# A change to a kernel

A Trainium2 kernel in raw Bass. Each change is traced through the code before it is run; then its result is given, and at the end why.

## The inputs

From the reference program:

~~~python
D_MODEL = 2048
BATCH = 1
SEQ = 256
DEPTH = 2
N_MIXERS = 2
RMS_EPS = 1e-6
LN_EPS = 1e-5
CONV_WIDTH = 31
DA_HEADS = 8
DA_HEAD_DIM = D_MODEL // (2 * DA_HEADS)
DA_V_DIM = 2 * DA_HEAD_DIM
ROPE_THETA = 500000.0
ROT_DIM = DA_HEAD_DIM // 4
Q_BLOCK = 128
D_FF = 5504
FFN_CONV_WIDTH = 3
N_CONF = (DEPTH + 1) // 2
N_ATTN = DEPTH // 2
kernel_name = "hybrid_conformer_diffattn_convffn"
_drawn_inputs = setup_inputs
def setup_inputs(seed: int = 0) -> dict:
    key = jax.random.key(seed)
    ks = jax.random.split(key, 32)
    f32 = jnp.float32
    D, F = D_MODEL, D_FF
    def nrm(k, shape, scale):
        return jax.random.normal(k, shape, f32) * scale
    x = jax.random.normal(ks[0], (BATCH, SEQ, D), f32)
    positions = jnp.broadcast_to(jnp.arange(SEQ, dtype=jnp.int32)[None, :], (BATCH, SEQ))
    return {
        "x": x,
        "positions": positions,
        "norm_mix": 1.0 + nrm(ks[1], (DEPTH, D), 0.01),
        "norm_ffn": 1.0 + nrm(ks[2], (DEPTH, D), 0.01),
        "norm_final": 1.0 + nrm(ks[3], (D,), 0.01),
        "conv_w_in": nrm(ks[4], (N_CONF, D, 2 * D), D ** -0.5),
        "conv_b_in": nrm(ks[5], (N_CONF, 2 * D), 0.01),
        "conv_dw": nrm(ks[6], (N_CONF, CONV_WIDTH, D), CONV_WIDTH ** -0.5),
        "conv_dw_b": nrm(ks[7], (N_CONF, D), 0.01),
        "conv_ln_g": 1.0 + nrm(ks[8], (N_CONF, D), 0.01),
        "conv_ln_b": nrm(ks[9], (N_CONF, D), 0.01),
        "conv_w_out": nrm(ks[10], (N_CONF, D, D), D ** -0.5),
        "conv_b_out": nrm(ks[11], (N_CONF, D), 0.01),
        "attn_w_qkv": nrm(ks[12], (N_ATTN, D, 2 * DA_HEADS * DA_HEAD_DIM * 2 + DA_HEADS * DA_V_DIM), D ** -0.5),
        "attn_lq1": nrm(ks[13], (N_ATTN, DA_HEAD_DIM), 0.1),
        "attn_lk1": nrm(ks[14], (N_ATTN, DA_HEAD_DIM), 0.1),
        "attn_lq2": nrm(ks[15], (N_ATTN, DA_HEAD_DIM), 0.1),
        "attn_lk2": nrm(ks[16], (N_ATTN, DA_HEAD_DIM), 0.1),
        "attn_subln_g": 1.0 + nrm(ks[17], (N_ATTN, DA_V_DIM), 0.01),
        "attn_w_o": nrm(ks[18], (N_ATTN, DA_HEADS * DA_V_DIM, D), (DA_HEADS * DA_V_DIM) ** -0.5),
        "ffn_w_gate": nrm(ks[19], (DEPTH, D, F), D ** -0.5),
        "ffn_w_up": nrm(ks[20], (DEPTH, D, F), D ** -0.5),
        "ffn_dw": nrm(ks[21], (DEPTH, FFN_CONV_WIDTH, F), FFN_CONV_WIDTH ** -0.5),
        "ffn_dw_b": nrm(ks[22], (DEPTH, F), 0.01),
        "ffn_w_down": nrm(ks[23], (DEPTH, F, D), F ** -0.5),
    }
def setup_inputs(seed=0):
    import zlib
    import numpy as np
    out = dict(_drawn_inputs(seed))
    spreads = {}
    factors = {'norm_mix': 5.653,
     'norm_ffn': 6.009,
     'norm_final': 34.613,
     'conv_b_in': 5.719,
     'conv_ln_g': 5.95,
     'conv_ln_b': 5.543,
     'conv_b_out': 9.286,
     'attn_lq1': 64.0,
     'attn_lk1': 51.52,
     'attn_subln_g': 64.0,
     'ffn_dw_b': 8.0,
     'conv_dw_b': 6.0,
     'attn_lq2': 5.556,
     'attn_lk2': 6.058}
    for name, (base, spread) in spreads.items():
        noise = np.random.default_rng([zlib.crc32(name.encode()), seed]).standard_normal(out[name].shape)
        drawn = base * np.exp(spread * noise) if base else spread * noise
        out[name] = __import__('jax').numpy.asarray(drawn.astype(out[name].dtype))
    for name, factor in factors.items():
        out[name] = (out[name] * factor).astype(out[name].dtype)
    return out
~~~

## The kernel

This version passes the check below. Parts that the changes do not touch are left out, as marked.

~~~python
from contextlib import ExitStack
import numpy as np
import concourse.bass as bass
from concourse import mybir
P = 128
F32 = mybir.dt.float32
F32R = mybir.dt.float32r
I32 = mybir.dt.int32
ALU = mybir.AluOpType
ACT = mybir.ActivationFunctionType
AX = mybir.AxisListType
HEADS = 8
# ... lines 13 to 17 left out
STAGES = 4
PIECES = 4
BANKS = 4
BLOCK_TILES = 16
PI_INT = int("3243F6A8885A308D313198A2E03707344A4093822299F31D0082EFA98EC4E6C89", 16)
def two_pi_pieces(scale_log2, count=5, bits=13):
# ... lines 24 to 36 left out
    forward, inverse, kernel = [np.ones(n)], [np.ones(n) / n], [np.ones(n)]
# ... lines 38 to 46 left out
    forward, inverse, kernel = (np.array(m) for m in (forward, inverse, kernel))
# ... lines 48 to 50 left out
        part = slice(h * m, (h + 1) * m)
# ... lines 52 to 61 left out
        self.engine, self.sem, self.base, self.i, self.per, self.k = engine, sem, 0, 0, 0, 0
    def turn(self, i, per):
        self.i, self.per, self.k = i, per, 0
    def done(self, turns=1):
        assert self.per == self.k, (self.per, self.k)
        self.base += turns * self.per
        self.i, self.per, self.k = 0, 0, 0
    def mark(self, instruction):
        instruction.then_inc(self.sem, 1)
        self.k += 1
        return self.k
    def value(self, k):
        return self.base + self.i * self.per + k
    def wait(self, k=None):
        self.engine.wait_ge(self.sem, self.value(self.k if k is None else k))
def trunk(nc, x_in, positions, norm_mix, norm_ffn, norm_final, conv_w_in, conv_b_in, conv_dw, conv_dw_b,
          conv_ln_g, conv_ln_b, conv_w_out, conv_b_out, attn_w_qkv, attn_lq1, attn_lk1, attn_lq2, attn_lk2,
          attn_subln_g, attn_w_o, ffn_w_gate, ffn_w_up, ffn_dw, ffn_dw_b, ffn_w_down, rope_rows, dft_rows, out):
    _, T, D = x_in.shape
    F = ffn_w_gate.shape[2]
    STACK = conv_dw.shape[0]
    TAPS = STACK // 3 - 1
    FTAPS = ffn_dw.shape[1]
    KD, KF, TB = D // P, F // P, T // P
# ... lines 86 to 88 left out
    SCALE = float(P) ** -0.5
    ROT = 32
    assert T == 256 and TB == 2 and KD == 16 and D == HEADS * 2 * P and F % P == 0 and KF % 2 == 1
    WIDE = 4 * P
    KB = BLOCK_TILES // 4
    CH = D // WIDE
    ND = (KF + KB - 1) // KB
    NB = {"conv_in": KD // KB, "conv_out": KD // KB, "down0": ND, "v": KD // KB, "wo": KD // KB, "down1": ND}
    B, C = {}, {}
# ... lines 98 to 101 left out
        B[name], C[name] = blocks, units
        blocks, units = blocks + nb, units + ncks
    BLOCKS = blocks
    ORDER = {name: [(c, j) for c in range(2 * CH if name == "conv_in" else CH) for j in range(NB[name])] for name in NB}
# ... lines 106 to 113 left out
    def columns(n):
        return [WIDE * min(KB // 2, depth(n) - h) for h in (0, KB // 2)]
    CONSTS = 6
    TAP_TURNS = {6: (0, 1), 7: (2, 3, 4), 8: (5, 6, 7)}
    CORR, n = {}, 0
# ... lines 119 to 127 stand in the diff
    STAT = {name: n for n, name in enumerate(["input", "conv_out", "down0", "wo", "down1"])}
    with ExitStack() as ctx:
        def sb(name, shape, dt=F32, stack=ctx):
            return stack.enter_context(nc.sbuf_tensor("sb_" + name, shape, dt))
        def sem(name):
            return ctx.enter_context(nc.semaphore(name))
        sb("lead", [P, 224])
        stage = sb("stage", [P, STAGES, BLOCK_TILES * P])
        w_hi = sb("w_hi", [P, PIECES, BLOCK_TILES // 2 * P], F32R)
        w_lo = sb("w_lo", [P, PIECES, BLOCK_TILES // 2 * P], F32R)
# ... lines 138 to 143 left out
        ident = sb("ident", [P, P])
# ... lines 145 to 150 left out
        row_scale = sb("row_scale", [P, len(STAT), TB])
        diag_row = sb("diag_row", [P, TB, P])
        corr = sb("corr", [P, BANKS, T])
# ... lines 154 to 158 left out
        par_c = sb("par_c", [P, 2 * KD + 2])
# ... lines 160 to 167 left out
        ln_sum = sb("ln_sum", [P, TB, CH, 6])
        ln_mean = sb("ln_mean", [P, TB, 2])
        ln_root = sb("ln_root", [P, TB])
        sb("edge", [P, 8])
        conv_mem = ExitStack()
        conv_op = sb("conv_op", [P, KD, 2 * T], F32R, stack=conv_mem)
        conv_mem.close()
        conv_mem = ExitStack()
        glu_op = sb("glu_op", [P, TB, 2, WIDE], F32R, stack=conv_mem)
        prod_op = sb("prod_op", [P, TB, 2, 2, WIDE], F32R, stack=conv_mem)
        prod = sb("prod", [P, TB * 2, WIDE], stack=conv_mem)
        in_rows = sb("in_rows", [P, 2, 2, WIDE], stack=conv_mem)
# ... lines 180 to 182 left out
        conv = sb("conv", [P, TB, D], stack=conv_mem)
        prev_op = sb("prev_op", [STACK, WIDE], F32R, stack=conv_mem)
# ... lines 185 to 229 left out
        acc = ctx.enter_context(nc.psum_tensor("acc", [P, BANKS, 2 * T], F32))
        aux = ctx.enter_context(nc.psum_tensor("aux", [P, 4, 2 * T], F32))
        tile_landed = [sem(f"tile_landed{q}") for q in range(2)]
        half_landed = sem("half_landed")
        x_first, first_hi, first_lo, rows_done = map(
# ... lines 235 to 239 left out
        hi_ready, lo_ready, pieces_done = map(sem, ["hi_ready", "lo_ready", "pieces_done"])
        evacuated = sem("evacuated")
        corr_ready = sem("corr_ready")
        gate_ready, gate_acted = sem("gate_ready"), sem("gate_acted")
        value_ready, operand_hi, operand_ready = map(sem, ["value_ready", "operand_hi", "operand_ready"])
        squared, sq_ready, root_ready, diag_row_ready, stat_ready, rms_ready = map(
            sem, ["squared", "sq_ready", "root_ready", "diag_row_ready", "stat_ready", "rms_ready"])
        resid_turned = sem("resid_turned")
        bias_loaded, gain_loaded, gained, const_ready = map(sem, ["bias_loaded", "gain_loaded", "gained", "const_ready"])
        consts_ready = sem("consts_ready")
        par_turned, par_kept = sem("par_turned"), sem("par_kept")
# ... lines 251 to 258 stand in the diff
            sem, ["prod_ready", "prod_high", "prod_split", "inverse_done", "conv_kept"])
        ln_ready, ln_rooted, ln_scaled, ln_turned, ln_silu = map(
            sem, ["ln_ready", "ln_rooted", "ln_scaled", "ln_turned", "ln_silu"])
        qk_ready, scored, biased, exped, prob_ready, prob_turned, prob_kept = map(
            sem, ["qk_ready", "scored", "biased", "exped", "prob_ready", "prob_turned", "prob_kept"])
        o_ready, o_squared, o_summed, o_stat, o_root, o_normed = map(
            sem, ["o_ready", "o_squared", "o_summed", "o_stat", "o_root", "o_normed"])
# ... lines 266 to 280 left out
        gate_t = [corr[:, 2 * b:2 * b + 2, :].rearrange("p a t -> p (a t)") for b in range(TB)]
        value_t = [t[:, :, :].rearrange("p a t -> p (a t)") for t in (summed, scaled)]
        block = ctx.enter_context(nc.Block())
        @block.sync
        def _(sp):
# ... lines 286 to 324 left out
            def load_in_rows(c):
                cols = slice(WIDE * c, WIDE * (c + 1))
# ... lines 327 to 329 left out
            def load_dw_bias(c):
                if c == 0:
                    sp.wait_ge(prod_cleared, 1)
                else:
                    sp.wait_ge(prod_split, 4 * c)
# ... lines 335 to 340 stand in the diff
            load_x(0, 2 * P).then_inc(x_first, 16)
            conv_in_block(0)
# ... lines 343 to 346 left out
            sp.dma_start(rope_c[:, :], rope_rows).then_inc(rope_loaded, 16)
            sp.dma_start(pos_i[:, :], positions[0:1, :].to_broadcast([ROT, T])).then_inc(rope_loaded, 16)
# ... lines 349 to 365 left out
            for at in range(2 * STAGES, len(ORDER["conv_in"])):
                conv_in_block(at)
                if at in (10, 17, 25):
                    load_dw_bias((at - 9) // 8)
                if at in (19, 27):
# ... lines 371 to 378 stand in the diff
            up(B["up0"], 0)
            wide("down0", down_r[0])
            with sp.Fori(0, HEADS) as i:
# ... lines 382 to 439 left out
        def _(act):
            act.dma_start(rows_d[:, :], norm_mix.rearrange("l (c p) -> (l c) p", p=P)).then_inc(par_d_loaded, 16)
            act.dma_start(stage[:, 0, WIDE:2 * WIDE], conv_w_in[0][P:2 * P, D:D + WIDE]).then_inc(tile_landed[1], 16)
            def warm_up(func, at=0):
                nc.scalar.activation(warm[:, at:at + 1], const[:, 0:1], func)
            def hi(i, n, h):
                per, first = n
                size, off = columns(first)[h], h * columns(first)[0]
                if first == 1 and h == 0:
                    act.wait_ge(half_landed, 16)
                elif h == 0 or first < 2:
                    act.wait_ge(landed[first % STAGES], 16 * (per // STAGES * i + first // STAGES + 1))
                if 2 * first + h >= PIECES:
                    act.wait_ge(pieces_done, 2 * per * i + 2 * first + h + 1 - PIECES)
                nc.scalar.activation(w_hi[:, (2 * first + h) % PIECES, 0:size],
                                     stage[:, first % STAGES, off:off + size], ACT.Copy).then_inc(hi_ready, 1)
# ... lines 456 to 471 left out
            def rms_root(n):
                act.wait_ge(sq_ready, n + 1)
                nc.scalar.activation(row_scale[:, n, :], sq_sum[:, n, :], ACT.Sqrt, bias=const[:, 0:1],
                                     scale=1.0 / D).then_inc(root_ready, 1)
# ... lines 476 to 484 left out
                                         accum_out=sq_parts[:, 0, b, q:q + 1]).then_inc(squared, 1)
            def open_gate(c):
# ... lines 487 to 516 stand in the diff
                act.wait_ge(dft_loaded, 16)
                nc.scalar.activation(kern_op[:, :, :], dft_in[0:STACK, 6:8, :], ACT.Copy).then_inc(taps_high, 1)
                nc.scalar.activation(taps_op[:, :], rows_t[:, :], ACT.Copy).then_inc(taps_high, 1)
            def keep_taps(n):
                act.wait_ge(taps_turned, n + 1)
                nc.scalar.activation(tap_rows[0:HALF, n % 2, WIDE * (n // 2):WIDE * (n // 2 + 1)],
                                     aux[0:HALF, n % BANKS, :], ACT.Copy).then_inc(taps_kept, 1)
# ... lines 524 to 534 left out
            for at in range(len(ORDER["conv_in"]) - 1):
# ... lines 536 to 564 left out
                if at == 15:
                    act.wait_ge(angle_abs, 1)
                    nc.scalar.activation(cos_t[:, :], cos_t[:, :], ACT.Sin, bias=const[0:ROT, 2:3],
# ... lines 568 to 598 stand in the diff
                    act.wait_ge(resid_turned, 4 * CH * (n - 1) + k + 1)
                    operand(0, normed[:, k, 0:T], aux[:, f, 0:T], par_d[:, gain * KD + k:gain * KD + k + 1], 0)
            def project(name, gain, ahead=2, norm=None):
                n, ends = STAT[name], ENDS[name]
                for at in range(CH * NB[name]):
                    m = B[name] + at
                    before = ends.get(at - 1)
                    if norm and at % 2 and at < 2 * CH - 1:
                        norm(at // 2 + 1)
                    if before is not None:
                        squares(n, before, C[name])
                    if ahead <= at + 2 and m + 2 < BLOCKS:
                        hi(0, (0, m + 2), 0)
                    if before is not None and gain is not None:
                        norm_hi(n, before, gain)
                    if ahead <= at + 2 and m + 2 < BLOCKS:
                        hi(0, (0, m + 2), 1)
                    if at == CH * NB[name] - 2:
                        warm_up(ACT.Sqrt)
                if gain is not None:
                    squares(n, CH - 1, C[name])
                    norm_hi(n, CH - 1, gain)
                    rms_root(n)
# ... lines 622 to 741 left out
        def _(dve):
            own = Steps(dve, dve_step)
            def lo(i, n, h):
                per, first = n
                size, off = columns(first)[h], h * columns(first)[0]
                dve.wait_ge(hi_ready, 2 * per * i + 2 * first + h + 1)
                slot = (2 * first + h) % PIECES
                nc.vector.tensor_tensor(w_lo[:, slot, 0:size], stage[:, first % STAGES, off:off + size],
                                        w_hi[:, slot, 0:size].bitcast(F32), ALU.subtract).then_inc(lo_ready, 1)
# ... lines 751 to 786 left out
            def lo_tile(q):
# ... lines 788 to 791 left out
                cols = slice(WIDE * q, WIDE * (q + 1))
                nc.vector.tensor_tensor(w_lo[:, 0, cols], stage[:, 0, cols], w_hi[:, 0, cols].bitcast(F32),
                                        ALU.subtract).then_inc(lo_ready if q else first_lo, 1)
            def x_lo(q, part=range(4)):
                for k in [4 * q + f for f in part]:
                    low_part(normed[:, k, :], aux[:, k % BANKS, 0:T], par_d[:, k:k + 1], OPER["x"] + k + 1)
            def keep_gate(c):
                dve.wait_ge(in_rows_loaded, 16 * 2 * (c + 1))
                dve.wait_ge(pieces_done, 2 * (8 * c + 4))
                for b in range(TB):
# ... lines 802 to 840 stand in the diff
                                            ALU.subtract).then_inc(prod_split, 1)
            def keep_params():
                keep(1, par_c[:, :], aux[:, 1, 0:2 * KD + 2])
                nc.vector.tensor_copy(par_d[:, 2 * KD:4 * KD], aux[:, 1, 2 * T - 2 * KD:2 * T])
                dve.wait_ge(par_turned, 3)
                for k in range(FTAPS + 1):
                    ins = nc.vector.tensor_copy(par_f[:, :, k * KF:(k + 1) * KF],
                                                aux[:, 0, k * 2 * KF:(k + 1) * 2 * KF
                                                    ].rearrange("p (l f) -> p l f", l=2))
                ins.then_inc(par_kept, 1)
                dve.wait_ge(par_kept, 3)
# ... lines 852 to 859 stand in the diff
                    src = conv[:, b, WIDE * c:WIDE * (c + 1)]
                nc.vector.bn_stats(ln_sum[:, b, c, :], src).then_inc(conv_measured, 1)
            def taps_lo():
                dve.wait_ge(taps_high, 2)
                nc.vector.tensor_tensor(kern_op[64:STACK, :, :], dft_in[64:STACK, 6:8, :],
                                        kern_op[64:STACK, :, :].bitcast(F32), ALU.subtract).then_inc(taps_ready, 1)
# ... lines 866 to 874 stand in the diff
                lo_tile(q)
            lo(0, (0, 0), 1)
            x_lo(0, [2, 3])
            x_lo(1)
            lo(0, (0, 1), 0)
            lo(0, (0, 1), 1)
            for at in range(len(ORDER["conv_in"]) - 1):
# ... lines 882 to 910 left out
                if at == 6:
                    dve.wait_ge(lam_loaded, 64)
                    own.mark(nc.vector.tensor_tensor(lam_prod[:, :, :], lam_rows[:, 0:2, :], lam_rows[:, 2:4, :], ALU.mult))
                    own.wait()
                    nc.vector.tensor_reduce(lam_sum[:, 0:2], lam_prod[:, :, :], AX.X, ALU.add).then_inc(lam_summed, 1)
                if at == 7:
                    dve.wait_ge(lam_exped, 1)
                    own.mark(nc.vector.tensor_tensor(lam_neg[:, :], lam_exp[:, 1:2], lam_exp[:, 0:1], ALU.subtract))
                    own.wait()
                    own.mark(nc.vector.tensor_scalar(lam_neg[:, :], lam_neg[:, :], LAMBDA_INIT, None, ALU.subtract))
# ... lines 921 to 963 stand in the diff
                    ins = nc.vector.tensor_tensor(resid[:, b, WIDE * c:WIDE * (c + 1)],
                                                  resid[:, b, WIDE * c:WIDE * (c + 1)],
                                                  bias_rows[:, WIDE * c:WIDE * (c + 1)], ALU.add)
                    own.mark(ins)
            def evict(name, c, at):
                dve.wait_ge(pieces_done, 2 * (B[name] + at + 1))
                for b in range(TB):
                    cols = resid[:, b, WIDE * c:WIDE * (c + 1)]
# ... lines 972 to 978 left out
            def regain(c):
                dve.wait_ge(gain_loaded, 16)
                dve.wait_ge(squared, TB * (CH * STAT["down1"] + c + 1))
                for b in range(TB):
                    cols = resid[:, b, WIDE * c:WIDE * (c + 1)]
                    nc.vector.tensor_tensor(cols, cols, gain_rows[:, WIDE * c:WIDE * (c + 1)],
                                            ALU.mult).then_inc(gained, 1)
            def project(name, gain, bias=False, ahead=2, norm=None):
                ends = ENDS[name]
                if bias:
                    own.turn(0, TB * CH)
                for at in range(CH * NB[name]):
                    m = B[name] + at
                    before = ends.get(at - 1)
                    if norm and at % 2 and at < 2 * CH - 1:
                        norm(at // 2 + 1)
                    if ahead <= at + 2 and m + 2 < BLOCKS:
                        lo(0, (0, m + 2), 0)
                    if before is not None and gain is not None:
                        norm_low(name, before, gain)
                    if at in ends and (gain is not None or ends[at] < CH - 1):
                        evict(name, ends[at], at)
                    if ahead <= at + 2 and m + 2 < BLOCKS:
# ... lines 1002 to 1010 stand in the diff
                    row_squares(STAT[name])
                    norm_low(name, CH - 1, gain)
                    row_scales(STAT[name])
            def hidden_low(i, name, e):
                low_part(hidden[:, 2 * i + e, :], acted[:, e, :], 1.0, OPER[name] + 2 * i + e + 1)
# ... lines 1016 to 1236 left out
        def _(pe):
# ... lines 1238 to 1292 left out
            def rows_first(name, end, blocks, operand, tiles):
                c = ORDER[name][end][0]
                first = C[name] + TB * c
                for b in range(TB):
                    bank = (first + b) % BANKS
                    for at in blocks:
                        n = B[name] + at
                        for h in range(2):
# ... lines 1301 to 1303 left out
                            for q in range(columns(n)[h] // WIDE):
                                k = KB * ORDER[name][at][1] + KB // 2 * h + q
                                wide = slice(WIDE * q, WIDE * (q + 1))
                                high, low = operand[:, k, b * P:(b + 1) * P], operand[:, k, T + b * P:T + (b + 1) * P]
                                nc.tensor.matmul(acc[:, bank, :], high, w_hi[:, slot, wide], start=False, stop=False)
                                nc.tensor.matmul(acc[:, bank, :], high, w_lo[:, slot, wide], start=False, stop=False)
                                ins = nc.tensor.matmul(acc[:, bank, :], low, w_hi[:, slot, wide], start=False,
# ... lines 1311 to 1315 left out
            def turn_resid(name, c):
                n = STAT[name]
                pe.wait_ge(evacuated, BANKS + C[name] + TB * (c + 1))
                if c > 0:
                    pe.wait_ge(operand_ready, OPER[name] + 4 * c)
                for f in range(4):
                    k = 4 * c + f
                    for b in range(TB):
# ... lines 1324 to 1331 stand in the diff
                        break
                    wide_block(name, at, operand, tiles, arrivals if c == 0 else (),
                               None if before is None else lambda: turn_resid(name, before), between)
            def stat(n):
                pe.wait_ge(diag_row_ready, TB * n)
                for b in range(TB):
                    ins = nc.tensor.matmul(aux[:, 3, T + b * P:T + (b + 1) * P], ones[:, :], diag_row[:, b, :],
# ... lines 1339 to 1342 left out
            def keep_clock(out, count):
                for _ in range(count):
                    nc.tensor.matmul(out, ones[:, :], ident[:, :], start=True, stop=True)
# ... lines 1346 to 1365 left out
            def turn_params():
# ... lines 1367 to 1371 left out
                for k in range(FTAPS + 1):
                    ins = turn_rows(0, k * 2 * KF, rows_f[:, k, :], 2 * KF)
                ins.then_inc(par_turned, 1)
            def triple(out, stationary, moving, begin, end):
                (s_hi, s_lo), (m_hi, m_lo) = stationary, moving
# ... lines 1377 to 1383 stand in the diff
                elif c < CH - 1:
                    pe.wait_ge(conv_kept, TB * c)
# ... lines 1386 to 1401 stand in the diff
                                     (prod_op[0:ROWS, b, m, 0, :], prod_op[0:ROWS, b, m, 1, :]), m == 0, m == 1)
                    ins.then_inc(inverse_done, 1)
            pe.wait_ge(par_d_loaded, 16)
            nc.tensor.transpose(acc[:, 0, 0:2 * KD], rows_d[:, :], ident[0:2 * KD, 0:2 * KD]).then_inc(par_turned, 1)
# ... lines 1406 to 1413 left out
            for at in range(len(ORDER["conv_in"])):
# ... lines 1415 to 1422 left out
                elif 0 < c < CH - 1 and j == 5:
                    halfway = lambda: inverse(c - 1, aux)
                if at == len(ORDER["conv_in"]) - 1:
                    rows_first("conv_in", at, [at], normed, KD)
                    break
# ... lines 1428 to 1458 stand in the diff
                block_mm(0, 4, B[name] + 1, C[name] + 1, normed, halfway=lambda: stat(STAT[before]))
                for j in range(2, 4):
                    block_mm(0, 4, B[name] + j, C[name] + j, normed)
                with pe.Fori(1, KF // 2) as i:
# ... lines 1463 to 1472 left out
            def scores(i):
                pe.wait_ge(qk_ready, 4 * i)
                for e in range(2):
                    nc.tensor.matmul(aux[:, e, 0:P], qk_t[:, e, 0:P], qk_t[:, 2 + e, 0:P], start=True, stop=True)
                    ins = nc.tensor.matmul(aux[:, e, P:3 * P], qk_t[:, e, P:2 * P], qk_t[:, 2 + e, :], start=True,
# ... lines 1478 to 1584 left out
~~~

## The check

Each version is built for the chip and then run in the instruction-level simulator with its race detector on. The run must end, and the outputs must be finite and agree with the reference within bounds. A version can fail by a data race, a semaphore race, a deadlock, NaN or inf, wrong values, a read of memory that it has not written, or a refusal by the build. The simulator fills memory that was never written with NaN and refuses most reads of bytes that still belong to an earlier tile.

## Change 1, to the kernel above

~~~diff
--- before.py
+++ after.py
@@ -119,9 +119,8 @@
     for name, count in [("up0", 2 * KF), ("qk", 2 * KD), ("v", 0), ("up1", 2 * KF)]:
         CORR[name], n = n, n + count
     GATE = {"up0": 0, "up1": KF}
-    BATCH = 1
     OPER, n = {}, 0
-    for name, count in [("x", KD), ("norm", KD // BATCH), ("conv_out", KD), ("up0", KF), ("down0", KD), ("attn", KD),
+    for name, count in [("x", KD), ("norm", KD + BANKS), ("conv_out", KD), ("up0", KF), ("down0", KD), ("attn", KD),
                         ("wo", KD), ("up1", KF)]:
         OPER[name], n = n, n + count
     OPER["end"] = n
@@ -251,8 +250,8 @@
         x_turned, in_rows_loaded, dft_loaded, taps_loaded = map(
             sem, ["x_turned", "in_rows_loaded", "dft_loaded", "taps_loaded"])
         dft_high, dft_ready, taps_turned, taps_kept = map(sem, ["dft_high", "dft_ready", "taps_turned", "taps_kept"])
-        prev_high, prev_split, prod_cleared, taps_high, taps_ready, dw_bias_loaded, conv_measured = map(
-            sem, ["prev_high", "prev_split", "prod_cleared", "taps_high", "taps_ready", "dw_bias_loaded", "conv_measured"])
+        prev_loaded, prod_cleared, taps_high, taps_ready, dw_bias_loaded, conv_measured = map(
+            sem, ["prev_loaded", "prod_cleared", "taps_high", "taps_ready", "dw_bias_loaded", "conv_measured"])
         gate_opened, glu_ready, glu_high, glu_split, forward_done = map(
             sem, ["gate_opened", "glu_ready", "glu_high", "glu_split", "forward_done"])
         prod_ready, prod_high, prod_split, inverse_done, conv_kept = map(
@@ -335,6 +334,12 @@
                 for b in range(TB):
                     sp.dma_start(prod[HALF:ROWS, 2 * b, :], conv_dw_b[0:1, WIDE * c:WIDE * (c + 1)]
                                  ).then_inc(dw_bias_loaded, 16)
+            def load_prev(c):
+                if c:
+                    sp.wait_ge(forward_done, 4 * c)
+                sp.wait_ge(glu_split, TB * c + 1)
+                for at, part in ((0, 0), (32, 1), (64, 0)):
+                    sp.dma_start(prev_op[at:at + 32, :].bitcast(F32), glu_op[P - 32:P, 0, part, :].bitcast(F32)).then_inc(prev_loaded, 16)
             def load_x(begin, end):
                 return sp.dma_start(resid[:, :, begin:end], x_in[0].rearrange("(b p) d -> p b d", p=P)[:, :, begin:end])
             width = D // X_PARTS
@@ -371,8 +376,11 @@
                     c = 2 + (at - 19) // 8
                     sp.wait_ge(evacuated, BANKS + 4 * (c - 1))
                     load_in_rows(c)
+                if at % 8 == 6:
+                    load_prev(at // 8 - 1)
             load_dw_bias(CH - 1)
             def load_bias():
+                load_prev(CH - 1)
                 sp.wait_ge(pieces_done, 2 * B["conv_out"])
                 sp.dma_start(bias_rows[:, :], conv_b_out[0:1, :].to_broadcast([P, D])).then_inc(bias_loaded, 16)
             wide("conv_out", w_out_r, load_bias)
@@ -487,30 +495,28 @@
                 for b in range(TB):
                     act.wait_ge(evacuated, BANKS + 4 * c + b + 1)
                     nc.scalar.activation(gate_t[b], gate_t[b], ACT.Sigmoid).then_inc(gate_opened, 1)
-            def glu_hi(c):
-                for b in range(TB):
+            def glu_hi(c, rows=range(TB)):
+                for b in rows:
                     act.wait_ge(glu_ready, TB * c + b + 1)
                     if c:
                         act.wait_ge(forward_done, 4 * (c - 1) + 2 * b + 2)
+                        act.wait_ge(prev_loaded, 48 * c)
                     nc.scalar.activation(glu_op[:, b, 0, :], value_t[b], ACT.Copy).then_inc(glu_high, 1)
-                act.wait_ge(glu_ready, TB * c + 1)
-                for at in (0, 64):
-                    nc.scalar.activation(prev_op[at:at + 32, :], value_t[0][P - 32:P, :], ACT.Copy).then_inc(prev_high, 1)
-            def prod_hi(c, b):
+            def prod_hi(c, b, parts=range(2)):
                 if c:
                     if b == 0:
                         act.wait_ge(inverse_done, TB * (c - 1) + 1)
                     else:
                         act.wait_ge(inverse_done, TB * c)
-                for m in range(2):
+                for m in parts:
                     act.wait_ge(prod_ready, 4 * c + 2 * b + m + 1)
                     if b == 0 and m == 0:
                         act.wait_ge(dw_bias_loaded, 16 * TB * (c + 1))
                     nc.scalar.activation(prod_op[0:ROWS, b, m, 0, :], prod[0:ROWS, 2 * b + m, :], ACT.Copy).then_inc(prod_high, 1)
             def keep_conv(c, b, banks, at_bank=0):
                 act.wait_ge(inverse_done, TB * c + b + 1)
-                if (c, b) == (CH - 1, TB - 1):
-                    act.wait_ge(conv_measured, TB * CH)
+                if c == CH - 1:
+                    act.wait_ge(conv_measured, TB * (CH - 1) + TB * b)
                 nc.scalar.activation(conv[:, b, WIDE * c:WIDE * (c + 1)], banks[:, at_bank + b, :], ACT.Copy).then_inc(conv_kept, 1)
             def taps_hi():
                 act.wait_ge(taps_loaded, 16)
@@ -568,31 +574,48 @@
                                          scale=-1.0).then_inc(angle_acted, 1)
                     nc.scalar.activation(sin_t[:, :], sin_t[:, :], ACT.Sin, scale=rope_c[:, 1:2]).then_inc(angle_acted, 1)
             last = CH - 1
-            glu_hi(last)
+            glu_hi(last, [0])
+            for h in range(2):
+                hi(0, (0, B["conv_out"] + 1), h)
+            glu_hi(last, [1])
+            prod_hi(last, 0, [0])
             keep_conv(last - 1, 0, acc)
-            prod_hi(last, 0)
+            prod_hi(last, 0, [1])
             keep_conv(last - 1, 1, acc)
-            prod_hi(last, 1)
-            keep_conv(last, 0, acc, TB)
-            hi(0, (0, B["conv_out"] + 1), 0)
             warm_up(ACT.Sqrt)
-            for b in range(TB):
+            prod_hi(last, 1, [0])
+            def ln_sqrt(b):
                 act.wait_ge(ln_ready, b + 1)
                 nc.scalar.activation(ln_root[:, b:b + 1], ln_mean[:, b, 1:2], ACT.Sqrt,
                                      bias=const[:, 1:2]).then_inc(ln_rooted, 1)
-            warm_up(ACT.Silu, 1)
+                warm_up(ACT.Silu, 1)
+            def first_quarter(b, between=None):
+                for k in range(BANKS):
+                    n = BANKS * b + k
+                    act.wait_ge(ln_turned, n + 1)
+                    dst = corr[:, k, b * P:(b + 1) * P]
+                    nc.scalar.activation(dst, aux[:, 2 * b + k // 2, k % 2 * P:(k % 2 + 1) * P], ACT.Silu,
+                                         bias=par_c[:, KD + k:KD + k + 1], scale=par_c[:, k:k + 1]).then_inc(ln_silu, 1)
+                    act.wait_ge(ln_silu, n + 1)
+                    nc.scalar.activation(conv_op[:, k, b * P:(b + 1) * P], dst, ACT.Copy).then_inc(operand_hi, 1)
+                    if between and k == 0:
+                        between()
             def norm_quarter(q):
                 for k in range(4 * q, 4 * q + 4):
-                    act.wait_ge(ln_turned, k + 1)
-                    if k >= BANKS:
-                        act.wait_ge(operand_ready, OPER["norm"] + k - BANKS + 1)
+                    n = BANKS + k
+                    act.wait_ge(ln_turned, n + 1)
+                    act.wait_ge(operand_ready, OPER["norm"] + n + 1 - BANKS)
                     nc.scalar.activation(corr[:, k % BANKS, :], aux[:, k % BANKS, 0:T], ACT.Silu,
                                          bias=par_c[:, KD + k:KD + k + 1], scale=par_c[:, k:k + 1]).then_inc(ln_silu, 1)
-                    act.wait_ge(ln_silu, k + 1)
+                    act.wait_ge(ln_silu, n + 1)
                     nc.scalar.activation(conv_op[:, k, 0:T], corr[:, k % BANKS, :], ACT.Copy).then_inc(operand_hi, 1)
-            norm_quarter(0)
+            ln_sqrt(0)
+            first_quarter(0, lambda: prod_hi(last, 1, [1]))
+            keep_conv(last, 0, acc, TB)
+            warm_up(ACT.Sqrt)
+            ln_sqrt(1)
+            first_quarter(1)
             keep_conv(last, 1, acc, TB)
-            hi(0, (0, B["conv_out"] + 1), 1)
             def norm_hi(n, c, gain):
                 for f in range(4):
                     k = 4 * c + f
@@ -802,39 +825,39 @@
                     nc.vector.scalar_tensor_tensor(out=gate_t[b], in0=acc[:, b, :], scalar=row_scale[:, 0, b:b + 1],
                                                    in1=in_rows[:, c % 2, 0, :], op0=ALU.mult,
                                                    op1=ALU.add).then_inc(evacuated, 1)
-            def glu(c):
-                for b in range(TB):
-                    if c == CH - 1 and b == 0:
-                        dve.wait_ge(rows_done, 1)
-                    else:
-                        dve.wait_ge(pieces_done, 2 * (8 * c + 8))
-                    nc.vector.scalar_tensor_tensor(out=value_t[b], in0=acc[:, TB + b, :], scalar=row_scale[:, 0, b:b + 1],
-                                                   in1=in_rows[:, c % 2, 1, :], op0=ALU.mult,
-                                                   op1=ALU.add).then_inc(evacuated, 1)
-                    if b and c < CH - 1:
-                        glu_lo(c, b - 1)
-                    dve.wait_ge(evacuated, BANKS + 4 * c + TB + b + 1)
-                    dve.wait_ge(gate_opened, TB * c + b + 1)
-                    nc.vector.tensor_tensor(value_t[b], value_t[b], gate_t[b], ALU.mult).then_inc(glu_ready, 1)
-                    if b or c == CH - 1:
-                        glu_lo(c, b)
+            def glu_value(c, b):
+                if c == CH - 1 and b == 0:
+                    dve.wait_ge(rows_done, 1)
+                else:
+                    dve.wait_ge(pieces_done, 2 * (8 * c + 8))
+                nc.vector.scalar_tensor_tensor(out=value_t[b], in0=acc[:, TB + b, :], scalar=row_scale[:, 0, b:b + 1],
+                                               in1=in_rows[:, c % 2, 1, :], op0=ALU.mult,
+                                               op1=ALU.add).then_inc(evacuated, 1)
+            def glu_gate(c, b):
+                dve.wait_ge(evacuated, BANKS + 4 * c + TB + b + 1)
+                dve.wait_ge(gate_opened, TB * c + b + 1)
+                nc.vector.tensor_tensor(value_t[b], value_t[b], gate_t[b], ALU.mult).then_inc(glu_ready, 1)
             def glu_lo(c, b):
                 dve.wait_ge(glu_high, TB * c + b + 1)
-                if b:
-                    nc.vector.tensor_tensor(prev_op[32:64, :], value_t[0][P - 32:P, :],
-                                            glu_op[P - 32:P, 0, 0, :].bitcast(F32), ALU.subtract).then_inc(prev_split, 1)
                 nc.vector.tensor_tensor(glu_op[:, b, 1, :], value_t[b], glu_op[:, b, 0, :].bitcast(F32),
                                         ALU.subtract).then_inc(glu_split, 1)
-            def multiply(c, b):
-                for m in range(2):
+            def glu(c):
+                glu_value(c, 0)
+                glu_gate(c, 0)
+                glu_value(c, 1)
+                glu_lo(c, 0)
+                glu_gate(c, 1)
+                glu_lo(c, 1)
+            def multiply(c, b, parts=range(2)):
+                for m in parts:
                     dve.wait_ge(forward_done, 4 * c + 2 * b + m + 1)
                     if c:
                         dve.wait_ge(prod_split, 4 * c + 2 * b + m - 3)
                     nc.vector.tensor_tensor(prod[0:HALF, 2 * b + m, :], aux[0:HALF, 2 * b + m, :],
                                             tap_rows[0:HALF, m, WIDE * c:WIDE * (c + 1)],
                                             ALU.mult).then_inc(prod_ready, 1)
-            def prod_lo(c, b):
-                for m in range(2):
+            def prod_lo(c, b, parts=range(2)):
+                for m in parts:
                     dve.wait_ge(prod_high, 4 * c + 2 * b + m + 1)
                     nc.vector.tensor_tensor(prod_op[0:ROWS, b, m, 1, :], prod[0:ROWS, 2 * b + m, :],
                                             prod_op[0:ROWS, b, m, 0, :].bitcast(F32),
@@ -852,8 +875,8 @@
                 own.mark(nc.vector.tensor_scalar(subln[:, :], par_c[:, 2 * KD:2 * KD + 2], 1.0 - LAMBDA_INIT, None,
                                                  ALU.mult))
             def measure_conv(c, b):
-                if (c, b) == (CH - 1, TB - 1):
-                    dve.wait_ge(inverse_done, TB * CH)
+                if c == CH - 1:
+                    dve.wait_ge(inverse_done, TB * c + b + 1)
                     src = acc[:, TB + b, :]
                 else:
                     dve.wait_ge(conv_kept, TB * c + b + 1)
@@ -866,9 +889,25 @@
                 nc.vector.tensor_tensor(taps_op[32:64, :], rows_t[32:64, :], taps_op[32:64, :].bitcast(F32),
                                         ALU.subtract).then_inc(taps_ready, 1)
             def norm_split(k):
-                dve.wait_ge(operand_hi, OPER["norm"] + k + 1)
+                dve.wait_ge(operand_hi, OPER["norm"] + BANKS + k + 1)
                 nc.vector.tensor_tensor(conv_op[:, k, T:2 * T], corr[:, k % BANKS, :],
                                         conv_op[:, k, 0:T].bitcast(F32), ALU.subtract).then_inc(operand_ready, 1)
+            def first_split(b, k):
+                cols = slice(b * P, (b + 1) * P)
+                dve.wait_ge(operand_hi, OPER["norm"] + BANKS * b + k + 1)
+                nc.vector.tensor_tensor(conv_op[:, k, T + b * P:T + (b + 1) * P], corr[:, k, cols],
+                                        conv_op[:, k, cols].bitcast(F32), ALU.subtract).then_inc(operand_ready, 1)
+            def ln_moments(b):
+                dve.wait_ge(conv_measured, TB * (CH - 1) + TB * b)
+                nc.vector.bn_aggr(ln_mean[:, b, :], ln_sum[:, b, :, :]).then_inc(ln_ready, 1)
+            def ln_invert(b):
+                dve.wait_ge(ln_rooted, b + 1)
+                own.mark(nc.vector.reciprocal(ln_root[:, b:b + 1], ln_root[:, b:b + 1]))
+                own.wait()
+            def ln_scale(b, first, count):
+                cols = conv[:, b, P * first:P * (first + count)]
+                nc.vector.tensor_scalar(cols, cols, ln_mean[:, b, 0:1], ln_root[:, b:b + 1], ALU.subtract,
+                                        ALU.mult).then_inc(ln_scaled, 1)
             own.turn(0, 1 + 3)
             for q in range(2):
                 x_lo(0, [q])
@@ -921,43 +960,52 @@
                 if at == 14:
                     dve.wait_ge(angle_ready, 1)
                     nc.vector.tensor_tensor(cos_t[:, :], cos_t[:, :], sin_t[:, :], ALU.max).then_inc(angle_abs, 1)
-            last = CH - 1
-            glu(last)
-            for b in range(TB):
-                multiply(last, b)
-                prod_lo(last, b)
-            for b in range(TB):
-                measure_conv(last - 1, b)
-            for b in range(TB):
-                measure_conv(last, b)
-                dve.wait_ge(conv_measured, TB * last + b + 1)
-                nc.vector.bn_aggr(ln_mean[:, b, :], ln_sum[:, b, :, :]).then_inc(ln_ready, 1)
             own.done()
             own.turn(0, TB)
+            last = CH - 1
+            glu_value(last, 0)
+            glu_gate(last, 0)
+            glu_lo(last, 0)
+            glu_value(last, 1)
+            glu_gate(last, 1)
+            multiply(last, 0, [0])
+            glu_lo(last, 1)
+            multiply(last, 0, [1])
+            prod_lo(last, 0)
+            measure_conv(last - 1, 0)
+            multiply(last, 1, [0])
+            measure_conv(last, 0)
+            ln_moments(0)
+            multiply(last, 1, [1])
+            ln_invert(0)
+            ln_scale(0, 0, 2)
+            prod_lo(last, 1, [0])
+            ln_scale(0, 2, 2)
+            first_split(0, 0)
+            prod_lo(last, 1, [1])
+            for k in range(1, BANKS):
+                first_split(0, k)
+            measure_conv(last - 1, 1)
+            for h in range(2):
+                lo(0, (0, B["conv_out"] + 1), h)
+            measure_conv(last, 1)
+            ln_moments(1)
+            ln_invert(1)
+            ln_scale(1, 0, 2)
+            ln_scale(1, 2, 2)
+            own.done()
+            for k in range(BANKS):
+                first_split(1, k)
             for b in range(TB):
-                dve.wait_ge(ln_rooted, b + 1)
-                own.mark(nc.vector.reciprocal(ln_root[:, b:b + 1], ln_root[:, b:b + 1]))
-            for q, first, count in ((0, 0, 2), (0, 2, 2), *((q, 4 * q, 4) for q in range(1, CH))):
-                for b in range(TB):
-                    if first == 0:
-                        own.wait(b + 1)
-                    elif q == CH - 1:
-                        dve.wait_ge(conv_kept, TB * last + b + 1)
-                    cols = conv[:, b, P * first:P * (first + count)]
-                    nc.vector.tensor_scalar(cols, cols, ln_mean[:, b, 0:1], ln_root[:, b:b + 1], ALU.subtract,
-                                            ALU.mult).then_inc(ln_scaled, 1)
-                if q == 1:
-                    for k in range(2):
-                        norm_split(k)
-                    lo(0, (0, B["conv_out"] + 1), 0)
-                if q == 2:
-                    for k in range(2, 4):
-                        norm_split(k)
-                    lo(0, (0, B["conv_out"] + 1), 1)
-            own.done()
+                ln_scale(b, 4, 4)
             def norm_quarter(q):
                 for k in range(4 * q, 4 * q + 4):
                     norm_split(k)
+                if q < CH - 1:
+                    for b in range(TB):
+                        if q == CH - 2:
+                            dve.wait_ge(conv_kept, TB * (CH - 1) + b + 1)
+                        ln_scale(b, 4 * q + 4, 4)
             def add_bias(c):
                 dve.wait_ge(bias_loaded, 16)
                 for b in range(TB):
@@ -1002,9 +1050,9 @@
                         lo(0, (0, m + 2), 1)
                     if gain is None and at - 2 in ends:
                         regain(ends[at - 2])
-                    if bias and at < CH:
-                        add_bias(at)
-                        if at == CH - 1:
+                    if bias and 2 <= at < CH + 2:
+                        add_bias(at - 2)
+                        if at == CH + 1:
                             own.wait()
                             own.done()
                 if gain is not None:
@@ -1324,8 +1372,10 @@
                         ins = nc.tensor.transpose(aux[:, f, b * P:(b + 1) * P], resid[:, b, k * P:(k + 1) * P],
                                                   ident[:, :])
                     ins.then_inc(resid_turned, 1)
-            def project(name, operand, tiles, arrivals, between=None, turn=True):
+            def project(name, operand, tiles, arrivals, between=None, turn=True, begin=0):
                 for at, (c, j) in enumerate(ORDER[name]):
+                    if at < begin:
+                        continue
                     before = ENDS[name].get(at - 1) if turn else None
                     if not turn and at == CH * NB[name] - 2:
                         rows_first(name, at + 1, [at, at + 1], operand, tiles)
@@ -1377,7 +1427,7 @@
                 nc.tensor.matmul(out, s_hi, m_hi, start=begin, stop=False)
                 nc.tensor.matmul(out, s_hi, m_lo, start=False, stop=False)
                 return nc.tensor.matmul(out, s_lo, m_hi, start=False, stop=end)
-            def forward(c, rows=range(TB)):
+            def forward(c, rows=range(TB), parts=range(2)):
                 if c == 0:
                     pe.wait_ge(dft_ready, 2)
                     pe.wait_ge(par_kept, 3)
@@ -1386,16 +1436,15 @@
                 for b in rows:
                     pe.wait_ge(glu_split, TB * c + b + 1)
                     if b:
-                        pe.wait_ge(prev_high, 2 * c + 2)
-                        pe.wait_ge(prev_split, c + 1)
-                    for m in range(2):
+                        pe.wait_ge(prev_loaded, 48 * (c + 1))
+                    for m in parts:
                         if b:
                             nc.tensor.matmul(aux[0:HALF, 2 * b + m, :], prev_dft[:, m, 0:HALF], prev_op[:, :],
                                              start=True, stop=False)
                         triple(aux[0:HALF, 2 * b + m, :], (dft_hi[:, m, 0:HALF], dft_lo[:, m, 0:HALF]),
                                (glu_op[:, b, 0, :], glu_op[:, b, 1, :]), b == 0, True).then_inc(forward_done, 1)
-            def inverse(c, banks, at_bank=0):
-                for b in range(TB):
+            def inverse(c, banks, at_bank=0, rows=range(TB)):
+                for b in rows:
                     for m in range(2):
                         pe.wait_ge(prod_split, 4 * c + 2 * b + m + 1)
                         ins = triple(banks[:, at_bank + b, :], (dft_hi[0:ROWS, 2 + m, :], dft_lo[0:ROWS, 2 + m, :]),
@@ -1428,31 +1477,60 @@
                 wide_block("conv_in", at, normed, KD, [(k, OPER["x"] + k + 1) for k in range(KD)] if at < 4 else (),
                            halfway, start_x)
             pe.wait_ge(evacuated, BANKS + C["conv_out"] - TB)
-            forward(CH - 1, [0])
-            inverse(CH - 2, acc)
-            forward(CH - 1, [1])
-            inverse(CH - 1, acc, TB)
-            keep_clock(aux[:, 3, 0:P], 9)
+            last = CH - 1
+            forward(last, [0])
+            inverse(last - 1, acc)
+            forward(last, [1], [0])
+            inverse(last, acc, TB, [0])
+            forward(last, [1], [1])
+            def turn_first(b):
+                for k in range(BANKS):
+                    if k % 2 == 0:
+                        pe.wait_ge(ln_scaled, 2 * b + k // 2 + 1)
+                    nc.tensor.transpose(aux[:, 2 * b + k // 2, k % 2 * P:(k % 2 + 1) * P],
+                                        conv[:, b, k * P:(k + 1) * P], ident[:, :]).then_inc(ln_turned, 1)
             def turn_norm(q):
-                if q:
-                    pe.wait_ge(ln_scaled, 2 * TB + TB * q)
+                pe.wait_ge(ln_scaled, 2 * TB + TB * q)
                 for k in range(4 * q, 4 * q + 4):
-                    if k in (0, 2):
-                        pe.wait_ge(ln_scaled, TB * (k // 2 + 1))
-                    if q:
-                        pe.wait_ge(ln_silu, k + 1 - BANKS)
+                    pe.wait_ge(ln_silu, k + 1)
                     for b in range(TB):
                         ins = nc.tensor.transpose(aux[:, k % BANKS, b * P:(b + 1) * P], conv[:, b, k * P:(k + 1) * P],
                                                   ident[:, :])
                     ins.then_inc(ln_turned, 1)
             def next_norm(at, k):
-                if at == 1 and k == 0:
-                    pe.wait_ge(conv_kept, TB * CH)
                 if at % 2 == 1 and at < 2 * CH - 1 and k == 1:
                     turn_norm(at // 2 + 1)
-            pe.wait_ge(conv_kept, TB * CH - 1)
-            turn_norm(0)
-            project("conv_out", conv_op, KD, [(k, OPER["norm"] + k + 1) for k in range(KD)], next_norm)
+            def open_project():
+                for b in range(TB):
+                    for at in range(2):
+                        c, n = ORDER["conv_out"][at][0], B["conv_out"] + at
+                        bank = (C["conv_out"] + TB * c + b) % BANKS
+                        pe.wait_ge(conv_kept, TB * (CH - 2) + TB * at + b + 1)
+                        for k in range(KB):
+                            h, q = divmod(k, KB // 2)
+                            slot, wide = (2 * n + h) % PIECES, slice(WIDE * q, WIDE * (q + 1))
+                            if (b, at, k) == (0, 0, 2):
+                                inverse(last, acc, TB, [1])
+                            elif (b, at, k) == (0, 1, 1):
+                                turn_first(1)
+                            elif (b, at, k) == (1, 1, 1):
+                                turn_norm(1)
+                            high = conv_op[:, k, b * P:(b + 1) * P]
+                            low = conv_op[:, k, T + b * P:T + (b + 1) * P]
+                            if b == 0 and q == 0:
+                                pe.wait_ge(lo_ready, 2 * n + h + 1)
+                            if at == 0:
+                                pe.wait_ge(operand_hi, OPER["norm"] + BANKS * b + k + 1)
+                            nc.tensor.matmul(acc[:, bank, :], high, w_hi[:, slot, wide], start=k == 0, stop=False)
+                            nc.tensor.matmul(acc[:, bank, :], high, w_lo[:, slot, wide], start=False, stop=False)
+                            if at == 0:
+                                pe.wait_ge(operand_ready, OPER["norm"] + BANKS * b + k + 1)
+                            ins = nc.tensor.matmul(acc[:, bank, :], low, w_hi[:, slot, wide], start=False, stop=False)
+                            if b == TB - 1 and q == 1:
+                                ins.then_inc(pieces_done, 1)
+            turn_first(0)
+            open_project()
+            project("conv_out", conv_op, KD, [(k, OPER["norm"] + BANKS + k + 1) for k in range(BANKS, KD)], next_norm, begin=2)
             def up(name, before):
                 arrivals = [(0, OPER[name] - 4)] + [(KD - 4 + f, OPER[name] - 3 + f) for f in range(4)]
                 block_mm(0, 4, B[name], C[name], normed, arrivals, lambda: turn_resid(before, CH - 1))
~~~

### Trace

1. The hunks, in order.
- `OPER["norm"]` grows from 16 to KD + BANKS = 20.
- `prev_high` and `prev_split` become `prev_loaded`; `load_prev(c)` fills `prev_op` by three DMAs from `glu_op`.
- Sync calls it at `at % 8 == 6` and in `load_bias`.
- Scalar: `glu_hi` and `prod_hi` take parts, `keep_conv` has a new `conv_measured` wait, and the tail gains `ln_sqrt` and `first_quarter`, with new counts in `norm_quarter`.
- Vector: `glu` is split up, `measure_conv(last, 0)` reads PSUM, and `first_split`, `ln_moments`, `ln_invert`, `ln_scale` appear with a new tail order; `add_bias` moves two blocks later.
- Tensor: `project` gains `begin`, `forward` and `inverse` take parts, and `turn_first` and `open_project` are new. They touch aux banks 0-3 and acc banks 0-3.

2. Who writes `prev_op` before `forward` reads it? `load_prev(c)` waits `glu_split >= 2c+1`, so both parts of `glu_op[:, 0]` are complete. Partitions 0:32 and 64:96 get the high part and 32:64 the low part, the old layout. Three DMAs give 48, and `forward` waits `48 * (c + 1)`: 48, 96, 192 for c = 0, 1, 3. The next group follows `forward_done >= 4c`, itself after the previous 48 arrived, so no increments of two groups mix. `glu_hi(c)` waits `48 * c` before overwriting `glu_op`, and `glu_lo` follows `glu_high`. Both memory directions are ordered.

3. Can the new sync waits block weight loads in a cycle? `load_prev(0)` comes after block 14's load, `load_prev(1)` after 22 and `load_prev(2)` after 30. Those slots need blocks 10, 18 and 26 split. `load_prev(3)` needs `glu_split` 7 and `forward_done` 12, both independent of `forward(3, [1])`. The exact places of the middle `forward` calls and of `load_bias` inside `wide` are left out; no cycle is visible.

4. Convolution tail. `inverse(2, acc)` uses banks 0 and 1 after `evacuated >= 4 + 16 - 2 = 18`, the last gate reads. `inverse(3, acc, TB, [0])` uses bank 2 after `prod_split` 13 and 14, which vector gives after both `glu_value(last, b)`. Measurements run (2,0) = 5, (3,0) = 6, (2,1) = 7, (3,1) = 8. `keep_conv(3, 0)` waits 2*3+0 = 6 and `keep_conv(3, 1)` waits 8, so vector's bn_stats and scalar's copy of one acc bank do not meet. `ln_moments` waits the same 6 and 8 and has all four chunks of its row.

5. Operand counts. `first_split` gives `operand_ready` 1-4 for b = 0 and 5-8 for b = 1. For k = 4, scalar has n = 8 and waits 8+1-4 = 5, exactly both halves of `corr[:, 0]`. `norm_split(4)` waits `operand_hi` 9 and the arrival is 9; k = 15 gives 20, equal to the enlarged range. `ln_scaled` reaches 4, then 6, 8, 10, matching `turn_norm`'s 6, 8, 10. `turn_norm(1)` waits `ln_silu` 5, 6, 7, 8 for banks 0-3, covering the last reads in each bank. These counts agree.

6. Does `open_project` deadlock? At (0,0,2) the inverse needs `prod_split` 16. Vector reaches it after `first_split(0, 0)`, and scalar's `prod_hi(last, 1, [1])` sits after k = 0 of `first_quarter(0)`; neither depends on the blocked matmul. At (0,1,0), `conv_kept` 7 follows `first_quarter(0)` and `lo_ready` 67 comes from vector's block 33 split. `hi` of block 33 needs `pieces_done` 63 and 64, from block 31. At (1,1,0), `conv_kept` 8 follows `first_quarter(1)`, whose transposes were issued at (0,1,1). Then `turn_norm(1)` needs `ln_scaled` 6, issued without waiting on project. Four increments from b = 1 bring `pieces_done` to 68. No cycle here.

7. acc banks in `open_project`: C["conv_out"] = 16, and the conv_out order is partly left out, but the uses imply c = 0 and 1 for at = 0 and 1. Then b = 0 uses banks 0 and 2 and b = 1 uses 1 and 3. The `conv_kept` waits are 5, 7, 6, 8, each the reader of that same bank. Closed.

8. Is the aux bank layout of `turn_first` safe against its reader? The destination is `aux[:, 2 * b + k // 2, k % 2 * P:(k % 2 + 1) * P]`. For b = 0: k = 0 is bank 0 columns 0:128, k = 1 is bank 0 columns 128:256, k = 2 and 3 are bank 1. Each transpose has its own `then_inc(ln_turned, 1)`. The only wait in the loop is `if k % 2 == 0: pe.wait_ge(ln_scaled, ...)`, so none stands between k = 0 and k = 1.

9. The reader, `first_quarter(0)`, waits `ln_turned >= n + 1`. At k = 0 that is 1, met when the first transpose ends. Scalar then reads `aux[:, 0, 0:128]` on all 128 partitions, while tensor is free to write `aux[:, 0, 128:256]` in the same bank and quadrants. Does a wait on either side order them? Scalar waits for 2 only at k = 1, after issuing the read; tensor waits for `ln_silu` only in `turn_norm`. Nothing orders the pair. The bytes differ, but the Trainium skill's PSUM page says a TensorE write and a ScalarE read in one bank and quadrant at once are a collision even on disjoint columns, and that guarding must be per bank.

10. The same pair recurs in bank 1 (k = 2 read, k = 3 write), and with b = 1 in banks 2 and 3, ln_turned 5 against the transpose that gives 6. By contrast `turn_norm` increments once after both halves of a bank, and puts successive k in different banks.

11. Earlier contents of those banks: banks 0 and 1 were read by `multiply(last, 0)` and banks 2 and 3 by `multiply(last, 1)`, both ahead of the matching `ln_scaled` on vector. Those handovers hold. `add_bias` moved to at 2..5 keeps its four calls, and `own` counts end at TB * CH; `evict` of chunk 0 lies at a left-out end, probably later.

12. Weighing: counts, buffer handovers and progress hold where printed. The one fault found is the unordered read and write of one PSUM bank in `turn_first` against `first_quarter`. The second transpose is issued directly behind the first, and the pair is met before any output. The remaining doubt is whether the check orders accesses by bank or only by bytes. The forecast is a report of a PSUM bank conflict there.

Verdict before the run: it fails with a data race (chance of passing: 38 in 100).

### Result

The version failed with a data race.

~~~text
PsumBankConflict: PSUM bank conflict (core 0): Activation READ(aux) and the earlier PE WRITE(aux) both use PSUM bank 4, partitions 0-31, and nothing orders them: the earlier instruction is PE instruction #926 and engine Activation is only synchronized with PE instructions through #925.
Prior Instruction I-5668 :  PE Matmult out=[dt.float32@aux_set+128:[[2048, 128], [1, 128]]] in=[dt.float32@sb_ident_set:[[128, 128], [1, 128]], dt.float32@sb_conv_set+128:[[4096, 128], [1, 128]]] start_tensor_calc=True stop_tensor_calc=True is_transpose=True tile_size=(128, 128) tile_position=(0, 0)  update:S[ln_turned]++1
Current Instruction I-1050 : ACT Activation wait:S[ln_turned]>=1 out=[dt.float32@sb_corr_set:[[1024, 128], [1, 128]]] in=[dt.float32@aux_set:[[2048, 128], [1, 128]], dt.float32@sb_par_c_set+16:[[34, 128], [1, 1]], dt.float32@sb_par_c_set:[[34, 128], [1, 1]], 0] func=ActivationFunctionType.Silu  update:S[ln_silu]++1
~~~

## Trying a fix

Step 9 found this fault: I-1050 waits `ln_turned` 1, while I-5668, PE #926, writes columns 128:256 of the same aux bank. The wait must cover both transposes of a bank; `n + 2 - k % 2` also mends step 10's pairs.

~~~diff
--- before.py
+++ after.py
@@ -593,5 +593,5 @@
                 for k in range(BANKS):
                     n = BANKS * b + k
-                    act.wait_ge(ln_turned, n + 1)
+                    act.wait_ge(ln_turned, n + 2 - k % 2)
                     dst = corr[:, k, b * P:(b + 1) * P]
                     nc.scalar.activation(dst, aux[:, 2 * b + k // 2, k % 2 * P:(k % 2 + 1) * P], ACT.Silu,
~~~

The waits become 2, 2, 4, 4 and 6, 6, 8, 8, so each bank is fully written before its first read. Both transposes of a bank follow one `ln_scaled` wait, and nothing blocks the second, so no new cycle arises. `turn_norm` already waits for the last readers. Counts and tiles stay as they were. What remains is a fault hidden behind this one, perhaps in left-out lines of the conv_out project; success is more likely. Chance of passing: 77 in 100.

The patched version passed the check.

The patched version passed, so neither a second fault nor a cycle showed behind the first; it was not run on a chip. The patch cures the fault: each bank's second transpose is complete before scalar's first read of that bank. It gives up only the overlap of that read with the second transpose; the wait at odd k is as before. The pairs in banks 1 to 3 were mended by the same line and not tested alone.

## Why change 1 failed

Two engines in one PSUM bank and quadrant have to be ordered, even at disjoint columns; the rule comes from the message and from the Trainium skill's PSUM page. Before the change, `turn_norm(0)` gave one `ln_turned` increment after both transposes of a bank and put the next k in another bank, so a wait per increment covered the whole bank.

A run on a chip could go wrong: the skill page says the hardware neither arbitrates nor stalls, raises `PSUM_COLLISION`, and colliding readers mostly get wrong data. Whether the two overlap in time on a chip was not tried.

The trace in hindsight. The forecast before the first run was right. Steps 8 and 9 decided it, and step 10 rightly extends it to the other three pairs. The result settles step 12's doubt whether accesses are ordered by bank or only by bytes: the pair has disjoint columns and is refused. Step 1 is wrong in one point: `OPER["norm"]` is a start offset and stays 16. What grows from 16 to 20 is the count listed for "norm", which moves `OPER["conv_out"]` from 32 to 36. The `operand_hi` and `operand_ready` numbers in step 5 are counted from `OPER["norm"]`. Steps 3, 7 and 11 rested partly on left-out lines (the middle `forward` calls, the `conv_out` order, the `evict` ends).

To carry over. When a change lets two engines access one PSUM bank and quadrant, check that every such pair is ordered, even at disjoint columns. Where several TensorE outputs share a bank and quadrant with an increment for each, a wait for the write of the columns that are read is not enough if another write there follows: either the reader waits for the last write there, or the later write waits for the read.
